# A change to a kernel

A Trainium2 kernel in raw Bass for eight cores. Each change is traced through the code before it is run; then its result is given, and at the end why.

## The inputs

From the reference program:

~~~python
D_MODEL = 1024
BATCH = 1
SEQ = 1024
DEPTH = 1
CHUNK = 64
MEM_LEN = 256
Q_BLOCK = 128
FOX_HEADS = 8
FOX_HEAD_DIM = 64
FOX_WIDTH = FOX_HEADS * FOX_HEAD_DIM
FORGET_BIAS = 2.0
SSM_GROUP = 16
SSM_WIDTH = 512
SSM_GROUPS = SSM_WIDTH // SSM_GROUP
SSM_STATE = 64
DT_MIN = 1e-3
DT_MAX = 1e-1
CA_HEADS = 8
CA_HEAD_DIM = 64
CA_WIDTH = CA_HEADS * CA_HEAD_DIM
CA_LEFT_CHUNKS = 8
CA_BAND = (CA_LEFT_CHUNKS + 1) * CHUNK
REL_MIN = -(CHUNK - 1)
REL_MAX = 4 * CHUNK
N_REL = REL_MAX - REL_MIN + 1
N_BRANCH = 3
XA_HEADS = 4
XA_HEAD_DIM = D_MODEL // XA_HEADS
D_FF = 2816
CONV_WIDTH = 3
DN_ALPHA = (2 * DEPTH) ** 0.25
DN_BETA = (8 * DEPTH) ** -0.25
LN_EPS = 1e-5
NEG_INF = -1e30
_SPLITS = (FOX_WIDTH, FOX_WIDTH, FOX_WIDTH, FOX_HEADS, SSM_WIDTH,
           CA_WIDTH, CA_WIDTH, CA_WIDTH, D_MODEL, D_MODEL, D_MODEL)
N_IN = sum(_SPLITS)
kernel_name = "hybrid_fox_s5_chunkattn_deepnorm"
~~~

The reference program's inputs, by name, type and shape, before any split over the cores:

~~~text
x: float32 [1, 1024, 1024]
mem: float32 [1, 256, 1024]
w_in: float32 [1, 1024, 6664]
b_in: float32 [1, 6664]
ssm_lambda_re: float32 [1, 32, 64]
ssm_lambda_im: float32 [1, 32, 64]
ssm_log_dt: float32 [1, 32]
ssm_b_re: float32 [1, 32, 64, 16]
ssm_b_im: float32 [1, 32, 64, 16]
ssm_c_re: float32 [1, 32, 16, 64]
ssm_c_im: float32 [1, 32, 16, 64]
ssm_d: float32 [1, 512]
ca_rel_bias: float32 [1, 8, 320]
w_fox_o: float32 [1, 512, 1024]
w_ssm_glu: float32 [1, 512, 2048]
w_ca_o: float32 [1, 512, 1024]
w_o: float32 [1, 1024, 1024]
xa_wq: float32 [1, 1024, 1024]
xa_wkv: float32 [1, 1024, 2048]
xa_wo: float32 [1, 1024, 1024]
ffn_w_up: float32 [1, 1024, 5632]
ffn_conv_w: float32 [1, 3, 2816]
ffn_conv_b: float32 [1, 2816]
ffn_w_down: float32 [1, 2816, 1024]
ln_g: float32 [1, 3, 1024]
ln_b: float32 [1, 3, 1024]
~~~

## The kernel

This version passes the check below. Parts that the changes do not touch are left out, as marked.

~~~python
from contextlib import ExitStack
import concourse.bass as bass
from concourse import mybir
F32 = mybir.dt.float32
F32R = mybir.dt.float32r
BF16 = mybir.dt.bfloat16
ALU = mybir.AluOpType
ACT = mybir.ActivationFunctionType
AXX = mybir.AxisListType.X
CORES = 8
P = 128
D = 1024
S = 1024
KD = D // P
HALF = 512
HD = 64
HEADS = 8
PAIRS = HEADS // 2
# ... lines 19 to 29 left out
MEM = 256
# ... lines 31 to 46 left out
PC = 4 * 256
STAGES = (("su", 2), ("fk", 2), ("fv", 2), ("ck", 2), ("cv", 2), ("fq", 2), ("cq", 2), ("gs", 4),
          ("glu", 4), ("gate", 8), ("foxo", 2), ("cao", 2), ("km", 4), ("wo", 4), ("vm", 3), ("xq", 4),
          ("vl", 1), ("xo", 4),
# ... lines 51 to 58 left out
PAIR_LIST = []
for _name, _count in STAGES[5:]:
    if _name in ("glu", "foxo", "cao"):
        PAIR_LIST += [(_name, j, [2 * SLOT0[_name] + j]) for j in range(2 * _count)]
    elif _name == "down":
        PAIR_LIST += [(_name, j, [2 * SLOT0[_name] + 6 * j + h for h in range(6)]) for j in range(4)]
    else:
        PAIR_LIST += [(_name, j, [2 * (SLOT0[_name] + j), 2 * (SLOT0[_name] + j) + 1])
                      for j in range(_count)]
PAIR0 = {}
for _m, (_name, _j, _) in enumerate(PAIR_LIST):
    PAIR0.setdefault(_name, _m)
PAIR_PIECE = {m: pcs for m, (_, _, pcs) in enumerate(PAIR_LIST)}
STAGE_PAIRS = {n: [m for m, (s, _, _) in enumerate(PAIR_LIST) if s == n] for n, _ in STAGES[5:]}
SLOT_END = {q // 2: m for m, pcs in PAIR_PIECE.items() for q in pcs}
def ring_place(q):
    return q % RING
EXTRA_HOMES = ((7, PAIR0["cao"]), (8, PAIR0["km"] - 1), (9, PAIR0["km"] - 1), (10, PAIR0["km"] - 1), (11, PAIR0["km"] - 1),
               (12, PAIR0["vl"]), (13, PAIR0["xo"]))
def homes():
    place, gate = {n: n % RAW_A for n in range(NA)}, {}
    free = [(-1, b) for b in range(7)] + sorted((m, b) for b, m in EXTRA_HOMES)
    for n in range(NA, N_SLOTS):
        gate[n], place[n] = free.pop(0)
        free = sorted(free + [(SLOT_END[n], place[n])])
    return place, gate
HOME, HOME_GATE = homes()
def pair_bank(m):
    name, j, _ = PAIR_LIST[m]
    if name == "vl":
        return 2
    if name in ("gs", "glu", "gate", "foxo", "cao"):
        return (2, 4, 5)[m % 3]
    if name in ("up", "down"):
        return 4 + (m - PAIR0["up"]) % 4
    return 4 + m % 2
# ... lines 95 to 100 stand in the diff
    return sum((PAIR_LIST[k][0] in ACT_EMPTIES) == act for k in range(m + 1))
X_BANK, XT_BANK, XV_BANK = (0, 1, 4, 5, 6), (7, 6), (0, 1)
CK_CHUNK = CAK // 2
BLOCKS = [(0, "u", 0, b) for b in range(NPB)] + [(f // 2, "o", f, 0) for f in range(4)]
BLOCKS += [(1, "u", 1, b) for b in range(NPB)]
OUTER = 6
OWN0, U1 = NPB, NPB + 4
SU_BLOCKS = len(BLOCKS)
for _s in range(2):
    BLOCKS += [(SLOT0["fk"] + _s, "fk", 2 * _s + f, c) for f in range(2) for c in range(2)]
for _s in range(2):
    BLOCKS += [(SLOT0["fv"] + _s, "fv", _s, b) for b in range(8)]
for _s in range(2):
    BLOCKS += [(SLOT0["ck"] + _s, "ck", 2 * _s + f, c) for f in range(2) for c in range(2)]
for _s in range(2):
    BLOCKS += [(SLOT0["cv"] + _s, "cv", _s, b) for b in range(6)]
FIRST = {}
for _j, (_s, _, _, _) in enumerate(BLOCKS):
    FIRST.setdefault(_s, _j)
N_BLOCKS = len(BLOCKS)
SPLIT_AFTER = {FIRST.get(_s + 1, N_BLOCKS) - 1: _s for _s in range(1, NA)}
SPLIT_AFTER[U1 + 2] = 0
def block_bank(j):
# ... lines 124 to 132 left out
for _t, _b in enumerate([1, 1, 2, 2, 3, 3] + [4, 4, 5, 6, 7, 8, 9, 10, 10, 11]):
# ... lines 134 to 136 left out
UNITS = [("fox", -1)] + [("fox", h) for h in range(HEADS)] + [("ca", -1)] + [("ca", h) for h in range(HEADS)]
N_UNITS = len(UNITS)
STEPS = [[0]] + [[2 * i + 1, 2 * i + 2] for i in range(PAIRS)]
STEPS += [[HEADS + 1 + u for u in step] for step in STEPS]
FIRST_FILL = STAGE_PAIRS["gs"][0]
_gs, _glu, _gate, _foxo = (STAGE_PAIRS[n] for n in ("gs", "glu", "gate", "foxo"))
# ... lines 143 to 147 left out
B_COL = {"fk": 0, "ck": 4, "fv": 8, "cv": 12, "su": 16, "fq": 20, "cq": 24, "gate": 28}
# ... lines 149 to 152 left out
HW = P // PAIRS
MB_RING = 4
def gate_tile(m):
    stage, j, _ = PAIR_LIST[m]
# ... lines 157 to 169 left out
def hybrid_layer(nc, xT, x_own, memT, w_slots, w_ff, b_ff, b_cols, su_bias, valid_u, valid_k, fox_halo_mask,
                 ca_mask, ca_halo_mask, halo_on, g_row, b_row, back_count, lam_re, lam_im, log_dt, b_re, b_im, c_re, c_im,
                 ssm_d, rel, rel_halo, conv, ln_cols, cum_scratch, out):
    with ExitStack() as ctx:
        sem = lambda name: ctx.enter_context(nc.semaphore(name))
        base, KB = 16512, 1024
        def at(name, kb, cols, dt=F32):
            return nc.alloc_sbuf_tensor_at(name, [P, cols], dt, offset=base + int(kb * KB))
        XH, XL = at("XH", 0, KD * NX, F32R), at("XL", 32.25, KD * NX, F32R)
        WH, WL = at("WH", 80.5, RING * PC, F32R), at("WL", 96.5, RING * PC, F32R)
        KTF, VF = at("KTF", 112.5, PAIRS * S), at("VF", 128.5, 8 * HALF)
        KTC, VC = at("KTC", 144.5, PAIRS * CAK), at("VC", 155.5, 6 * HALF)
# ... lines 182 to 189 left out
        UTOK = at("UTOK", 144.5625, NPB * HALF)
        WF = at("WF", 159, KD * FFC, F32R)
        MG_ = at("MAGS", 136.5, ST * P)
        R12 = at("R12", 159, 2 * ST * 2 * NPB)
        ZZ = at("ZZ", 161, 2 * ST * NPB)
        SS = at("SS", 162.5, 2 * ST * NPB)
        HT_ = at("HORNER", 164, 2 * ST * NPB)
        IDN, ONES = at("IDN", 184, P), at("ONES", 184.5, P)
        IDB, CMB = at("IDB", 185, P, BF16), at("CMB", 185.25, P, BF16)
        BC, WARM = at("BC", 185.5, 52), at("WARM", 185.71875, 1)
        CONV, LNC = at("CONV", 185.75, FF_TILES * 4), at("LNC", 186.125, 4 * KD)
        DC = at("DC", 186.375, 8)
        MX = at("MX", 186.5, 8)
        UOWN = at("UOWN", 186.5625, PAIRS * OWN)
        PRM = at("PRM", 188.625, ST * NPRM)
        SP = at("SP", 189.75, 24 * ST)
        BT, CT = at("BT", 191.25, 4 * 256), at("CT", 195.25, ST * 64)
        BP = at("BP", 199.25, 2 * 512)
        GT = at("GT", 203.25, 2 * 448)
        VK8 = at("VK8", 203.25, S)
        VROW, SUB = at("VROW", 203.25, PRIOR), at("SUB", 191.25, HALF)
        VROWR, SUBH, SUBL = at("VROWR", 161, PRIOR, F32R), at("SUBH", 193.25, HALF, F32R), at("SUBL", 164.5, HALF, F32R)
        BACKN = at("BACKN", 167, P)
# ... lines 213 to 220 stand in the diff
        SBH = at("SBH", 40.25, S)
        MBH, MBT = at("MBH", 171.625, S), at("MBT", 175.75, S)
        HT = at("HT", 48.25, 2 * P)
        GATES = at("GATES", 49.5, 24 * OWN)
        TG = at("TG", 62, 2 * 2 * OWN)
        QF, QC = at("QF", 175.75, PAIRS * OWN), at("QC", 177.8125, PAIRS * OWN)
        OF, OC = at("OF", 179.875, PAIRS * OWN), at("OC", 181.9375, PAIRS * OWN)
        XRES = at("XRES", 167.5, KD * OWN)
        QBD = {"fox": at("QBDF", 205.3125, PAIRS * HW), "ca": at("QBDC", 205.8125, PAIRS * HW)}
        CAM, CAMH = at("CAM", 188.75, CAQ), at("CAMH", 191.25, CAH)
# ... lines 231 to 236 stand in the diff
        MXX = at("MXX", 56, 4 * (XH_HEADS + 1))
        SXH, HTX = at("SXH", 41.25, MEM), at("HTX", 42.25, 2 * 8)
        QBX = at("QBX", 42.5, 64)
        XF = at("XF", 44.5, KD * OWN)
        LNT = at("LNT", 49.5, 4 * OWN)
        HP = at("HP", 112.5, FF_TILES * QN)
        CV, GL = at("CV", 62, 2 * QN), at("GL", 63, 2 * QN)
# ... lines 244 to 249 stand in the diff
        v4 = lambda t, k, c, n: t[:, :].rearrange("p (k c n) -> p k c n", k=k, c=c)
        xh, xl = v3(XH, KD, NX), v3(XL, KD, NX)
        oxp, hp = v3(OXP, KD, OWN), v3(HP, FF_TILES, QN)
        gates, tg = v3(GATES, 24, OWN), v4(TG, 2, 2, OWN)
        uown, qf, qc, of, oc = (v3(t, PAIRS, OWN) for t in (UOWN, QF, QC, OF, OC))
        rt, sq, xf, qx, mgd, xres = (v3(t, KD, OWN) for t in (RT, SQ, XF, QX, MGD, XRES))
        ktf, ktc, vf, vc = v3(KTF, PAIRS, S), v3(KTC, PAIRS, CAK), v3(VF, 8, HALF), v3(VC, 6, HALF)
        pt = v4(PT, 2, 8, OWN)
        vt = v4(VT, ST, 2, VN)
        utok = v3(UTOK, NPB, HALF)
        pair_out = lambda m, w=OWN: bank(PAIR_BANK[m])[:, 0:2 * w].rearrange("p (f n) -> p f n", f=2)
        def wh(q):
            return WH[:, ring_place(q) * PC:(ring_place(q) + 1) * PC]
        def wl(q):
            return WL[:, ring_place(q) * PC:(ring_place(q) + 1) * PC]
        def loads_before(n):
            return sum(HOME[k] == HOME[n] for k in range(1, n + 1))
        def raw_piece(q):
            return RAWS[HOME[q // 2]][:, q % 2 * PC:(q % 2 + 1) * PC]
        params, wff_loaded, sub_loaded = sem("params_loaded"), sem("ff_weights_loaded"), sem("su_bias_loaded")
        sub_hi, sub_lo = sem("su_bias_hi"), sem("su_bias_lo")
        xraw = [sem(f"x_loaded{k}") for k in range(KD)]
        x_hi, x_lo, wff_hi, wff_lo = sem("x_hi"), sem("x_lo"), sem("ff_hi"), sem("ff_lo")
        raw = [sem(f"w_loaded{b}") for b in range(len(RAWS))]
        w0_hi, w0_lo, w_hi, w_lo = sem("w_first_hi"), sem("w_first_lo"), sem("w_hi"), sem("w_lo")
        rates, ff_lo = sem("rates_loaded"), sem("forget_remainders")
        pair_done, pr_act, pr_dve = sem("pair_done"), sem("pair_emptied_by_act"), sem("pair_emptied_by_dve")
        pool_set, wff_clear, consts = sem("pool_set"), sem("ff_weights_cleared"), sem("consts_built")
        su, sa = sem("setup_dve"), sem("setup_act")
        ff_done, cum_out = sem("forget_logits_done"), sem("cum_stored")
        blk_done, blk_free = sem("block_done"), sem("block_copied")
        bt_turned, bt_copied = sem("bt_turned"), sem("bt_copied")
        mags, tt_ready, tt_turned, tj_copied = (sem("magnitudes"), sem("table_ready"), sem("table_turned"),
                                                sem("table_copied"))
        g_done, g_mult, g_used, h0 = sem("g_done"), sem("g_mult"), sem("g_used"), sem("start_state")
        bu, turned, yadd, scanned, back, h_ready, ch, y_done = (
            sem("scan_" + n) for n in ("bu", "turned", "yadd", "scanned", "back", "state", "ch", "y_done"))
        xres_loaded = sem("own_x_loaded")
        qbd_ready = sem("q_halo_ready")
        glu_sig = sem("glu_sigmoid")
        masks_in, halo_in, halo_ready, ca_ready = (sem("chunk_masks_loaded"), sem("halo_bias_loaded"),
                                                   sem("halo_bias_ready"), sem("ca_bias_ready"))
        mb_fox = [sem(f"fox_rows{b}") for b in range(MB_RING)]
        mb_ca = [sem(f"ca_bias{b}") for b in range(MB_RING)]
        halo_clear = sem("halo_bias_cleared")
        s_ready, s_sum, nmax, exp_done, rsum, p_ready = (sem("att_" + n) for n in (
            "scores", "summed", "nmax", "exp", "rsum", "p_ready"))
        t_ready, t_copied, ht_copied, pv, o_copied = (sem("att_" + n) for n in (
            "turned", "t_copied", "halo_cols", "pv", "o_copied"))
        ffs, ffa, cum_ready, b_ready = (sem("forget_logs"), sem("forget_softplus"), sem("cum_ready"),
# ... lines 300 to 305 stand in the diff
                                               "scaled", "masked")} for k in range(2)]
        ln3 = {n: sem("ln3_" + n) for n in ("params", "turned", "copied", "stats", "step", "sqrt", "ready",
                                              "normed", "scaled", "shifted")}
        xa = {n: sem("xa_" + n) for n in ("q_halo", "s", "max", "nmax", "exp", "rsum", "p", "t", "copied",
                                          "halo_cols", "pv", "out")}
        conv_step, gelu_done = sem("conv_step"), sem("gelu_done")
        out_stored = sem("out_stored")
        spv = lambda j: SP[:, ST * j:ST * j + ST]
        def last_block(n):
            return FIRST.get(n + 1, N_BLOCKS) - 1
        def split_hi(act, q):
            n, h = divmod(q, 2)
            if h == 0:
                act.wait_ge(raw[HOME[n]], 16 * loads_before(n))
                if q >= RING:
                    act.wait_ge(blk_done, last_block(n - RING // 2) + 1)
            act.activation(wh(q), raw_piece(q), ACT.Copy).then_inc(w_hi, 1)
        def split_lo(eng, q):
            eng.wait_ge(w_hi, q - 1)
            eng.tensor_tensor(wl(q), raw_piece(q), wh(q).bitcast(F32), ALU.subtract).then_inc(w_lo, 1)
        def wait_lo(eng, q):
            eng.wait_ge(w_lo, q - 1)
        wf = v3(WF, KD, FFC)
        w0_slice = lambda t, k: t(k // 4)[:, k % 4 * 256:k % 4 * 256 + 256]
        def emptied(m):
            return (pr_act if PAIR_LIST[m][0] in ACT_EMPTIES else pr_dve), emptied_count(m)
        def wait_banks(eng, m):
            if PAIR_BEFORE[m] is not None:
                eng.wait_ge(*emptied(PAIR_BEFORE[m]))
# ... lines 335 to 340 stand in the diff
            dst = pair_out(m)
            nk = x.shape[1]
            wait_banks(pe, m)
            wait_loaded(pe, m)
            for f in range(2):
                for k in range(nk):
                    if ready and f == 0 and k % 4 == 0:
                        pe.wait_ge(*ready(k // 4))
                    w = raw_piece(PAIR_PIECE[m][k // 4])
                    c0 = k % 4 * 256 + f * P
                    mm = pe.matmul(dst[:, f, :], w[:, c0:c0 + P], x[:, k, :], start=(k == 0), stop=(k == nk - 1))
            mm.then_inc(pair_done, 1)
        def pe_su_bias(pe, j):
            _, _, a, b = BLOCKS[j]
            for part in (SUBH, SUBL):
                mm = pe.matmul(bank(block_bank(j))[:, 0:256], VROWR[32:33, P * b:P * b + P],
                               part[32:33, 256 * a:256 * a + 256], start=False, stop=(part is SUBL))
            mm.then_inc(blk_done, 1)
        def pe_first(pe):
            pe.wait_ge(wff_lo, 1)
            for k in range(KD):
                pe.wait_ge(x_lo, k + 1)
                for x_ in (xh, xl):
# ... lines 364 to 378 left out
        def pe_own(pe, j):
            s, _, a, _ = BLOCKS[j]
            if j == OWN0 + 2:
                pe.wait_ge(raw[HOME[1]], 16)
            pe.wait_ge(blk_free, bank_before(j) + 1)
            for k in range(KD):
                w = raw_piece(2 * s + k // 4)
# ... lines 386 to 389 left out
        def pe_block(pe, j):
# ... lines 391 to 395 left out
            dst = bank(block_bank(j))
            for k in range(KD):
                q, kk = 2 * s + k // 4, k % 4
                if kind in ("u", "fv", "cv"):
                    p0 = {"u": P * b, "fv": K0 + P * b, "cv": CA0 + (64 + P * (b - 1) if b else 0)}[kind]
                    w = slice(kk * 256, kk * 256 + 256)
                    for x_, w_ in ((xh, wh), (xh, wl), (xl, wh)):
                        mm = pe.matmul(dst[:, 0:256], x_[:, k, p0:p0 + P], w_(q)[:, w],
                                       start=(k == 0 and x_ is xh and w_ is wh),
                                       stop=(k == KD - 1 and x_ is xl and kind != "u"))
                else:
                    p0, n = {"fk": (K0 + HALF * b, HALF),
                             "ck": (CA0 + CK_CHUNK * b, CK_CHUNK)}[kind]
                    w = slice(kk * 256 + a % 2 * P, kk * 256 + a % 2 * P + P)
                    for i, (w_, x_) in enumerate(((wh, xh), (wh, xl), (wl, xh))):
                        mm = pe.matmul(dst[:, 0:n], w_(q)[:, w], x_[:, k, p0:p0 + n],
# ... lines 412 to 416 left out
        def act_block(act, j):
# ... lines 418 to 420 left out
            if kind in ("u", "fv", "cv"):
                dst = {"u": utok, "fv": vf, "cv": vc}[kind][:, b, 256 * a:256 * a + 256]
                act.activation(dst, src[:, 0:256], ACT.Copy).then_inc(blk_free, 1)
            else:
                dst, n, scale, col = {"o": (uown[:, a, :], OWN, 1.0, "su"),
# ... lines 426 to 429 left out
                act.activation(dst, src[:, 0:n], ACT.Identity, bias=BC[:, c:c + 1],
# ... lines 431 to 456 left out
        def pe_scan_in(pe, k):
            i, tau = divmod(k, 4)
            r = slice(32 * tau, 32 * tau + 32)
# ... lines 460 to 516 left out
        def pool_scan(pool, k):
            if k < ST:
# ... lines 519 to 524 left out
                pool.tensor_tensor(YG[:, g + OWN:g + 2 * OWN], t4(3), t4(2), ALU.subtract).then_inc(yadd, 1)
            if k:
# ... lines 527 to 532 left out
                pool.tensor_tensor(HH[:, h:h + OWN], p4(0), p4(1), ALU.subtract)
                pool.tensor_tensor(HH[:, h + OWN:h + 2 * OWN], p4(2), p4(3), ALU.add).then_inc(h_ready, 1)
        head_index = lambda u: u - 1 if UNITS[u][0] == "fox" else u - 2
        unit_of_head = lambda v: v + 1 if v < HEADS else v + 2
        score_col = lambda u: 0 if UNITS[u][1] < 0 or UNITS[u][1] % 2 == 0 else 6 * HALF
        turn_bank = lambda u, g: bank(score_col(u) // HALF + g)
        def halo_rows(t, r):
            q, e = divmod(r, 2)
            return t[HEADS * q + e:HEADS * q + HEADS:2, :]
        def prob_tile(u):
            return SBH[:, :] if UNITS[u][1] < 0 else SB[:, head_index(u) % 2 * S:(head_index(u) % 2 + 1) * S]
        def pe_scores(pe, step):
            units = STEPS[step]
# ... lines 546 to 548 left out
            if step:
                pe.wait_ge(t_copied, 2 * units[0])
            if step == 1:
                pe.wait_ge(y_done, PAIRS)
            if h < 0:
                pe.wait_ge(qbd_ready, 1 if kind == "fox" else 2)
                for c in range(0, n, HALF):
                    w = min(HALF, n - c)
                    for p in range(PAIRS):
                        g = slice(HW * p, HW * p + HW)
# ... lines 559 to 563 left out
            for c in range(0, n, HALF):
                w = min(HALF, n - c)
                last = c + w == n
                for u in units:
                    r = slice(HD * (UNITS[u][1] % 2), HD * (UNITS[u][1] % 2) + HD)
# ... lines 569 to 577 left out
        def pe_turn(pe, u, g):
# ... lines 579 to 581 left out
            for i, (col, _) in enumerate(turns(u)[g]):
                mm = pe.transpose(turn_bank(u, g)[:, i * P:(i + 1) * P], src[:, col:col + P], IDN[:, :])
            mm.then_inc(t_ready, 1)
        def act_turn(act, u, g):
# ... lines 586 to 590 left out
            if h < 0:
                c0 = (0 if kind == "fox" else P) + 16 * b0
                act.activation(HT[:, c0:c0 + 16 * n].rearrange("p (b g r) -> p b g r", g=PAIRS, r=4),
                               src.rearrange("p b (g r) -> p b g r", r=HW)[:, :, :, 0:4],
                               ACT.Copy).then_inc(t_copied, 1)
            else:
                i = head_index(u) // 2
                if i and g == 0:
                    act.wait_ge(pv, 2 * i)
                act.activation(pt[:, h % 2, b0:b0 + n, HALO:OWN], src, ACT.Copy).then_inc(t_copied, 1)
        def pool_halo_cols(pool, i):
            fox = i < PAIRS
            pool.wait_ge(t_copied, 2 if fox else 2 * (HEADS + 2))
            if i:
                pool.wait_ge(pv, 2 * i)
            c0, n, b0 = (0, 8, 0) if fox else (P, 4, 1)
            src = HT[:, c0 + 16 * b0:c0 + 16 * (b0 + n)].rearrange("p (b g q e) -> p g e b q", g=PAIRS, q=HALO, e=2)
            pool.tensor_copy(pt[:, :, 0:n, 0:HALO], src[:, i % PAIRS]).then_inc(ht_copied, 1)
        def pe_values(pe, step):
            units = STEPS[step]
# ... lines 611 to 618 left out
            first = HT[0:64, P:P + 16].rearrange("p (g q e) -> p g q e", g=PAIRS, q=HALO)
            for b in range(8 if kind == "fox" else 6):
                for u in units:
                    h = UNITS[u][1]
                    hh = h % 2
                    rows, cols = slice(HD * hh, HD * hh + HD), slice(HD * h, HD * h + HD)
# ... lines 625 to 641 left out
                    if last:
                        mm.then_inc(pv, 1)
        def act_values(act, step):
            units = STEPS[step]
# ... lines 646 to 649 left out
            act.wait_ge(pv, 2 * i + 2)
            dst, c = (of, B_COL["fv"] + p) if kind == "fox" else (oc, B_COL["cv"] + p)
            act.activation(dst[:, p, :], bank(3)[:, 0:OWN], ACT.Identity,
                           bias=BC[:, c:c + 1]).then_inc(o_copied, 1)
        def dve_rowmax(dve, u):
# ... lines 655 to 659 left out
            else:
# ... lines 661 to 663 left out
                else:
                    dve.wait_ge(ca_ready, v - HEADS + 1)
# ... lines 666 to 686 left out
        def pe_sums(pe, dst, src, w, ready, done):
            pe.wait_ge(*ready)
            for k in range(KD):
                mm = pe.matmul(dst[:, 0:w], ONES[:, :], src[:, k, :], start=(k == 0), stop=(k == KD - 1))
            mm.then_inc(done, 1)
        halves_of = lambda h: slice(4 * h, 4 * h + 4)
# ... lines 693 to 702 left out
        def dve_ln_begin(dve, which, x, w):
            ln = lns[which]
            dve.wait_ge(ln["mean"], 1)
            for h in range(2):
                dve.tensor_tensor(x[:, halves_of(h), :], x[:, halves_of(h), :],
                                  bank(0)[:, 0:w].unsqueeze(1).to_broadcast([P, 4, w]),
                                  ALU.subtract).then_inc(ln["centred"], 1)
# ... lines 710 to 752 left out
        def dve_ln_mask(dve):
            ln = lns[1]
            for h in range(2):
                ks = halves_of(h)
                dve.wait_ge(*((ln["scaled"], 4) if h else (ln["scaled0"], 1)))
                dve.tensor_scalar(xf[:, ks, 0:HALO], xf[:, ks, 0:HALO], DC[:, 6:7], None,
                                  ALU.mult).then_inc(ln["masked"], 1)
        ptx = v4(PTX, 2, 2, OWN)
        km, vm = v3(KM, KD, MEM), v3(VM, 2, D)
        x_rows = lambda u: slice(0, 2 * XH_HEADS) if u == 0 else slice(0, P)
        x_prob = lambda u: SXH[:, :] if u == 0 else SX[:, (u - 1) * MEM:u * MEM]
        x_col = lambda r, j, u: MXX[r, j * (XH_HEADS + 1) + u:j * (XH_HEADS + 1) + u + 1]
        def pe_x_scores(pe, u):
# ... lines 766 to 768 left out
            for c in chunks:
                q = QBX[:, 8 * c:8 * c + 8] if u == 0 else qx[:, c, HALO:OWN]
                mm = pe.matmul(bank(X_BANK[u])[x_rows(u), 0:MEM], q, km[:, c, :], start=(c == chunks[0]),
                               stop=(c == chunks[-1]))
            mm.then_inc(xa["s"], 1)
        def dve_x_max(dve, u):
            r = x_rows(u)
            dve.wait_ge(xa["s"], u + 1)
            dve.reduce_max(x_col(r, 0, u), bank(X_BANK[u])[r, 0:MEM], AXX).then_inc(xa["max"], 1)
            dve.wait_ge(xa["max"], u + 1)
            dve.tensor_scalar(x_col(r, 1, u), x_col(r, 0, u), -1.0, None, ALU.mult).then_inc(xa["nmax"], 1)
        def act_x_exp(act, u):
            r = x_rows(u)
            act.wait_ge(xa["nmax"], u + 1)
            act.activation(x_prob(u)[r, :], bank(X_BANK[u])[r, 0:MEM], ACT.Exp, bias=x_col(r, 1, u),
# ... lines 784 to 800 left out
        def act_x_turn(act, u):
            src = bank(XT_BANK[u % 2])[:, 0:2 * P].rearrange("p (b q) -> p b q", q=P)
            act.wait_ge(xa["t"], u + 1)
            if u == 0:
                act.activation(HTX[:, :].rearrange("p (b q) -> p b q", b=2), src[:, :, 0:2 * XH_HEADS],
                               ACT.Copy).then_inc(xa["copied"], 1)
            else:
                if u >= 3:
                    act.wait_ge(xa["pv"], u - 2)
                act.activation(ptx[:, (u - 1) % 2, :, HALO:OWN], src, ACT.Copy).then_inc(xa["copied"], 1)
        x_out = lambda h: bank(XV_BANK[h % 2]).rearrange("p (c n) -> p c n", c=2)[:, :, 0:OWN]
        def pe_x_values(pe, h):
# ... lines 813 to 816 left out
            if h == XH_HEADS - 1:
                pe.wait_ge(*emptied(PAIR0["vl"]))
            for c2 in range(2):
                f0 = (2 * h + c2) * P
                for c in range(2):
                    mm = pe.matmul(x_out(h)[:, c2, :], vm[:, c, f0:f0 + P], ptx[:, h % 2, c, :],
                                   start=(c == 0), stop=(c == 1))
            mm.then_inc(xa["pv"], 1)
        def act_x_values(act, h):
            act.wait_ge(xa["pv"], h + 1)
            act.activation(oxp[:, 2 * h:2 * h + 2, :], x_out(h), ACT.Copy).then_inc(xa["out"], 1)
# ... lines 828 to 835 left out
        def act_residual(act):
            for h in range(2):
                act.wait_ge(ln3["turned"], h + 1)
                act.activation(XFT[:, h * HALF:(h + 1) * HALF], bank(2 + h), ACT.Copy).then_inc(ln3["copied"], 1)
        def pe_down(pe, m):
            wait_banks(pe, m)
            wait_loaded(pe, m)
            dst = bank(PAIR_BANK[m])[:, 0:256]
            for k in range(FF_TILES):
                pe.wait_ge(*emptied(STAGE_PAIRS["up"][k]))
                w = raw_piece(PAIR_PIECE[m][k // 4])
                mm = pe.matmul(dst, hp[:, k, :], w[:, k % 4 * 256:(k % 4 + 1) * 256], start=(k == 0),
                               stop=(k == FF_TILES - 1))
            mm.then_inc(pair_done, 1)
        def dve_down(dve, m):
            j = m - PAIR0["down"]
# ... lines 852 to 858 left out
        def dve_rows(dve, chain):
            dve.wait_ge(ln3["stats"], 4)
            chain(dve.bn_aggr(STATS[:, 24:26], STATS[:, 0:24]))
            dve.tensor_scalar(stat(2), stat(1), LN_EPS, None, ALU.add).then_inc(ln3["step"], 1)
# ... lines 863 to 874 left out
        def act_rows(act):
            act.wait_ge(ln3["step"], 1)
# ... lines 877 to 889 left out
        def _(sp_):
            def load(n):
# ... lines 892 to 899 left out
                elif HOME_GATE[n] >= 0:
                    sp_.wait_ge(pair_done, HOME_GATE[n] + 1)
                elif HOME[n] < RAW_A:
                    for h in range(2):
                        wait_lo(sp_, 2 * (NA - RAW_A + HOME[n]) + h)
                elif HOME[n] < 4:
# ... lines 906 to 908 left out
                sp_.dma_start(RAWS[HOME[n]][:, :], w_slots[n]).then_inc(raw[HOME[n]], 16)
            for k in range(KD):
                sp_.dma_start(XRAW[:, k * NX:(k + 1) * NX], xT[k]).then_inc(xraw[k], 16)
                c0 = k * 256
                sp_.dma_start(RAWS[HOME[0]][:, c0:c0 + 256], w_slots[0][:, c0:c0 + 256]).then_inc(xraw[k], 16)
# ... lines 914 to 921 left out
        def _(pool):
# ... lines 923 to 943 left out
            for dst, src in small:
                pool.dma_start(dst, src).then_inc(params, 16)
            pool.wait_ge(cum_ready, 1)
            pool.dma_start(cum_scratch, FFE[0:8, :]).then_inc(cum_out, 16)
            for k in range(ST + 1):
# ... lines 949 to 952 left out
                if k == MBH_TILES:
# ... lines 954 to 956 left out
                    for r in range(4):
                        pool.dma_start(MBH[r:P:HW, :], cum_scratch[r % 2:HEADS:2, :]).then_inc(halo_in, 16)
# ... lines 959 to 965 left out
            pool.wait_ge(y_done, PAIRS)
# ... lines 967 to 974 left out
            def rows(v):
# ... lines 976 to 978 left out
                if v < HEADS:
                    pool.dma_start(MB[b][:, :], cum_scratch[v:v + 1, :].partition_broadcast(P)).then_inc(mb_fox[b], 16)
                else:
                    pool.dma_start(MB[b][:, 0:CAQ], rel[v - HEADS]).then_inc(mb_ca[b], 16)
            def mask_rows(v):
                b = v % MB_RING
                pool.wait_ge(masks_in, 80)
                pool.wait_ge(mb_ca[b], 16 * ((v - HEADS) // MB_RING + 1))
# ... lines 987 to 989 left out
            for i in range(HEADS):
                pool_halo_cols(pool, i)
                for v in range(2 * i + MB_RING, min(2 * i + MB_RING + 2, 2 * HEADS)):
# ... lines 993 to 997 left out
                elif i == 1:
# ... lines 999 to 1001 left out
                    pool.dma_start(MRAW[:, :].rearrange("p (k t) -> p k t", k=KD),
                                   memT.rearrange("k p t -> p k t")).then_inc(mem_loaded, 16)
                for v in range(2 * i + 2, 2 * i + 4):
                    if HEADS <= v < 2 * HEADS:
                        mask_rows(v)
            pool.wait_ge(pv, 2 * HEADS)
# ... lines 1008 to 1011 left out
            pool.wait_ge(*emptied(PAIR0["xq"] + 3))
# ... lines 1013 to 1015 left out
            for h in range(XH_HEADS):
                pool.wait_ge(xa["copied"], 1)
                if h >= 2:
                    pool.wait_ge(xa["pv"], h - 1)
# ... lines 1020 to 1022 left out
            for dst, src in ((GROW, g_row), (BROW, b_row)):
                pool.dma_start(dst[:, :], src.partition_broadcast(P)).then_inc(ln3["params"], 16)
# ... lines 1025 to 1027 left out
        def _(act):
            act.dma_start(WFF[:, :], w_ff).then_inc(wff_loaded, 16)
            for dst, src in ((SP[:, 0:16], lam_re), (SP[:, 16:32], lam_im), (SP[:, 32:48], log_dt)):
                act.dma_start(dst, src).then_inc(rates, 16)
# ... lines 1032 to 1035 left out
            act.activation(wf[:, :, 0:8], v3(WFF, KD, 8), ACT.Copy).then_inc(wff_hi, 1)
            for k in range(KD):
                act.wait_ge(xraw[k], 32)
                act.activation(xh[:, k, :], XRAW[:, k * NX:(k + 1) * NX], ACT.Copy).then_inc(x_hi, 1)
                act.activation(w0_slice(wh, k), w0_slice(raw_piece, k), ACT.Copy).then_inc(w0_hi, 1)
# ... lines 1041 to 1052 left out
            act.activation(SUBH[32:33, :], SUB[32:33, :], ACT.Copy).then_inc(sub_hi, 1)
            act.activation(VROWR[32:33, :], VROW[32:33, :], ACT.Copy).then_inc(sub_hi, 1)
# ... lines 1055 to 1069 left out
            def copy_bt():
                for c in range(2):
                    act.wait_ge(bt_turned, c + 1)
                    act.activation(BT[:, c * HALF:(c + 1) * HALF], bank(6 + c), ACT.Copy).then_inc(bt_copied, 1)
            def copy_table(n):
                g = TABLE_GROUPS - 1 - n
                act.wait_ge(tt_turned, n + 1)
                act.activation(TJ[:, g * HALF:(g + 1) * HALF], bank(4 + n % 4), ACT.Copy).then_inc(tj_copied, 1)
# ... lines 1078 to 1089 left out
            act.wait_ge(y_done, PAIRS)
            act.activation(UOWN[:, :], UOWN[:, :], ACT.Gelu_apprx_tanh).then_inc(y_act, 1)
            def after_pair(m):
                stage, j, _ = PAIR_LIST[m]
                two = slice(2 * j, 2 * j + 2)
# ... lines 1095 to 1097 left out
                ps = pair_out(m, 256 if stage in ("km", "vm", "vl") else OWN)
# ... lines 1099 to 1113 left out
                    if j >= 2:
                        act.wait_ge(*emptied(m - 2))
                    act.activation(tg[:, j % 2, 0, :], ps[:, 1, :], ACT.Tanh, scale=0.5).then_inc(glu_sig, 1)
                elif stage == "km":
                    act.activation(km[:, two, :], ps, ACT.Copy, scale=0.0625).then_inc(pr_act, 1)
                elif stage == "xq":
                    act.activation(qx[:, two, :], ps, ACT.Copy).then_inc(pr_act, 1)
                else:
                    c = j + (len(STAGE_PAIRS["vm"]) if stage == "vl" else 0)
                    act.activation(vm[:, :, c * 256:(c + 1) * 256], ps, ACT.Copy).then_inc(pr_act, 1)
            for m in STAGE_PAIRS["fq"] + STAGE_PAIRS["cq"]:
                after_pair(m)
            act_exp(act, 0)
            after_pair(FIRST_FILL)
            for step, (before, behind) in enumerate(FILL):
                for u in STEPS[step]:
                    act_turn(act, u, 0)
                    act_turn(act, u, 1)
                for m in before:
                    after_pair(m)
                if step + 1 < len(STEPS):
                    for u in STEPS[step + 1]:
                        act_exp(act, u)
# ... lines 1137 to 1146 stand in the diff
                    act_ln_sqrt(act, 0, OWN)
                    act_ln_scale(act, 0, rt, xf, OWN)
            for m in STAGE_PAIRS["xq"]:
                after_pair(m)
            for u in range(XH_HEADS + 1):
                act_x_exp(act, u)
            for u in range(XH_HEADS + 1):
                act_x_turn(act, u)
                if u >= 2:
                    act_x_values(act, u - 2)
                if u == 2:
                    after_pair(PAIR0["vl"])
            act_x_values(act, XH_HEADS - 1)
            act_ln_begin(act, 1, rt, sq, OWN)
            act_ln_sqrt(act, 1, OWN)
            act_ln_scale(act, 1, rt, xf, OWN)
            for i, m in enumerate(STAGE_PAIRS["up"]):
                if i == 2:
                    act_residual(act)
                act.wait_ge(conv_step, 4 * i + 4)
                act.activation(GL[:, i % 2 * QN:(i % 2 + 1) * QN], CV[:, i % 2 * QN:(i % 2 + 1) * QN],
                               ACT.Gelu_apprx_tanh).then_inc(gelu_done, 1)
            act.activation(WARM[:, :], DC[:, 5:6], ACT.Sqrt)
            act_rows(act)
        @block.tensor
        def _(pe):
# ... lines 1173 to 1208 left out
            for m in STAGE_PAIRS["fq"] + STAGE_PAIRS["cq"]:
                pe_pair(pe, m, xres)
            def filler(m):
                stage = PAIR_LIST[m][0]
                if stage == "glu":
                    pe.wait_ge(y_act, 1)
                    pe_pair(pe, m, uown)
                elif stage == "foxo":
                    pe.wait_ge(o_copied, PAIRS)
                    pe_pair(pe, m, of)
                elif stage == "cao":
                    pe.wait_ge(o_copied, 2 * PAIRS)
                    pe_pair(pe, m, oc)
                else:
                    pe_pair(pe, m, xres)
            pe.wait_ge(blk_free, N_BLOCKS)
            pe_scores(pe, 0)
            filler(FIRST_FILL)
            pe.wait_ge(*emptied(PAIR0["cq"] + 1))
            for step, (before, behind) in enumerate(FILL):
                for u in STEPS[step]:
                    pe_turn(pe, u, 0)
                    pe_turn(pe, u, 1)
                for m in before:
                    filler(m)
                if step + 1 < len(STEPS):
                    pe_scores(pe, step + 1)
                pe_values(pe, step)
                for m in behind:
# ... lines 1238 to 1256 stand in the diff
                pe_pair(pe, m, mgd, lambda i: (merged, 2 * i + 2))
            for j, m in enumerate(STAGE_PAIRS["vm"]):
                memory_pair(m)
                if j == 0:
                    pe_sums(pe, bank(0), rt, OWN, emptied(PAIR0["wo"] + 3), lns[0]["mean"])
                elif j == 1:
                    pe_variance(pe, 0, sq, OWN)
            for m in STAGE_PAIRS["xq"]:
                pe_pair(pe, m, xf, lambda i: (lns[0]["scaled"], 4) if i else (lns[0]["scaled0"], 1))
            pe.wait_ge(*emptied(PAIR0["xq"] + 3))
            for u in range(XH_HEADS + 1):
                pe_x_scores(pe, u)
            memory_pair(PAIR0["vl"])
            for u in range(XH_HEADS + 1):
                pe_x_turn(pe, u)
                if u >= 2:
                    pe_x_values(pe, u - 2)
            pe_x_values(pe, XH_HEADS - 1)
            pe.wait_ge(xa["out"], XH_HEADS)
            for m in STAGE_PAIRS["xo"]:
                pe_pair(pe, m, oxp)
            pe_ln(pe, 1, rt, sq, OWN, emptied(PAIR0["xo"] + 3))
            for i, m in enumerate(STAGE_PAIRS["up"]):
# ... lines 1280 to 1282 left out
            for m in STAGE_PAIRS["down"]:
                pe_down(pe, m)
        @block.vector
        def _(dve):
# ... lines 1287 to 1301 left out
            TT(wf[:, :, 32:40], v3(WFF, KD, 8), wf[:, :, 0:8].bitcast(F32), ALU.subtract).then_inc(wff_lo, 1)
# ... lines 1303 to 1336 left out
            def doubled(m):
# ... lines 1338 to 1340 left out
                TT(E(0, m), v(16), v(17), ALU.subtract)
                link(STT(E(1, m), c, 2.0, s, ALU.mult, ALU.mult))
                unit(E(0, m), E(1, m))
            for k in range(KD):
                dve.wait_ge(x_hi, k + 1)
                TT(xl[:, k, :], XRAW[:, k * NX:(k + 1) * NX], xh[:, k, :].bitcast(F32),
                   ALU.subtract).then_inc(x_lo, 1)
                dve.wait_ge(w0_hi, k + 1)
                TT(w0_slice(wl, k), w0_slice(raw_piece, k), w0_slice(wh, k).bitcast(F32),
                   ALU.subtract).then_inc(w0_lo, 1)
# ... lines 1351 to 1361 left out
            TT(SUBL[32:33, :], SUB[32:33, :], SUBH[32:33, :].bitcast(F32), ALU.subtract).then_inc(sub_lo, 1)
# ... lines 1363 to 1393 left out
            link(TT(v(16), v(16), v(17), ALU.subtract))
# ... lines 1395 to 1399 left out
            for c, (x1, x2, op) in enumerate(((br, bi, ALU.subtract), (bi, br, ALU.add))):
                TT(t3(BTMP[:, 0:256]), x2, gb(20), ALU.mult)
                link(TT(t3(BBAR[:, c * 256:(c + 1) * 256]), x1, gb(19), ALU.mult))
                for g in range(2):
                    r = slice(64 * g, 64 * g + 64)
# ... lines 1405 to 1411 left out
            def phases():
                dve.memset(vt[:, :, 0, 0:1], 1.0)
                link(dve.memset(vt[:, :, 1, 0:1], 0.0))
                for m in range(8):
# ... lines 1416 to 1421 left out
                    link(TT(vt[:, :, 0, n0:n0 + n], tmp(0), tmp(1), ALU.subtract))
# ... lines 1423 to 1425 left out
            def table_rows():
                dve.wait_ge(mags, 1)
                table, magnitude = v4(TT_, ST, 2, P), v3(MG_, ST, P)
                TT(table[:, :, 0, :], magnitude, vt[:, :, 0, 0:P], ALU.mult)
                TT(table[:, :, 1, :], magnitude, vt[:, :, 1, 0:P], ALU.mult).then_inc(tt_ready, 1)
            def forget_sums():
                link(TS(FFB[0:8, :], FFB[0:8, :], 0.0, None, ALU.min))
                dve.wait_ge(ffa, 2)
                link(TT(FFB[0:8, :], FFB[0:8, :], FFE[0:8, :], ALU.subtract))
                link(dve.tensor_tensor_scan(FFE[0:8, :], DC[0:8, 5:6].to_broadcast([8, S]),
                                            FFB[0:8, :], 0.0, ALU.mult, ALU.subtract))
                TT(FFE[0:8, :], FFE[0:8, :], VK8[0:8, :], ALU.add).then_inc(cum_ready, 1)
            def start_state():
# ... lines 1439 to 1446 left out
                link(TT(z(1), r(1, 0), r(0, 1), ALU.subtract))
                TT(tmp(0), z(0), last(0), ALU.mult)
                link(TT(tmp(1), z(1), last(1), ALU.mult))
                link(TT(s(0), tmp(0), tmp(1), ALU.subtract))
# ... lines 1451 to 1456 left out
                for n in range(1, NPB):
# ... lines 1458 to 1461 left out
                    TT(v(9), v(9), v(10), ALU.subtract)
# ... lines 1463 to 1486 left out
            def after_pair(m):
                stage, j, _ = PAIR_LIST[m]
                two = slice(2 * j, 2 * j + 2)
# ... lines 1490 to 1496 left out
                if stage == "glu":
                    g, t = gates[:, 8 + j, :], tg[:, j % 2, 0, :]
                    dve.wait_ge(glu_sig, j + 1)
                    if j == 0:
                        dve.wait_ge(*emptied(STAGE_PAIRS["gs"][-1]))
# ... lines 1502 to 1504 left out
                elif stage == "foxo":
                    g = gates[:, two, :]
                    if j == 0:
                        dve.wait_ge(*emptied(STAGE_PAIRS["gate"][-1]))
# ... lines 1509 to 1511 left out
                elif stage == "cao":
# ... lines 1513 to 1516 left out
                elif stage == "wo":
                    STT(rt[:, two, :], xres[:, two, :], DOUBLED * ALPHA, ps, ALU.mult, ALU.add).then_inc(pr_dve, 1)
                else:
                    STT(rt[:, two, :], xf[:, two, :], ALPHA, ps, ALU.mult, ALU.add).then_inc(pr_dve, 1)
            def halo_queries(kind, q):
                dve.wait_ge(*emptied(PAIR0["fq" if kind == "fox" else "cq"] + 1))
                for h in range(HEADS):
                    p, hh = divmod(h, 2)
                    r = slice(HD * hh, HD * hh + HD)
                    cp = dve.tensor_copy(QBD[kind][r, HW * p + hh:HW * p + hh + 3:2], q[r, p, 0:HALO])
                cp.then_inc(qbd_ready, 1)
            dve.wait_ge(pool_set, 2)
            for kind, q in (("fox", qf), ("ca", qc)):
                halo_queries(kind, q)
            dve_rowmax(dve, 0)
            dve_normalise(dve, 0)
            after_pair(FIRST_FILL)
            for step, (before, behind) in enumerate(FILL):
                for m in before:
                    after_pair(m)
                if step + 1 < len(STEPS):
                    for u in STEPS[step + 1]:
                        dve_rowmax(dve, u)
                    for u in STEPS[step + 1]:
# ... lines 1541 to 1554 stand in the diff
                after_pair(m)
            for u in range(XH_HEADS + 1):
                dve_x_max(dve, u)
            for u in range(XH_HEADS + 1):
                dve_x_normalise(dve, u)
            for m in STAGE_PAIRS["xo"]:
                after_pair(m)
            dve_ln_begin(dve, 1, rt, OWN)
            dve_ln_end(dve, 1, rt, xf, OWN, chain)
            dve_ln_mask(dve)
            for i, m in enumerate(STAGE_PAIRS["up"]):
                ps = pair_out(m)
                cv = CV[:, i % 2 * QN:(i % 2 + 1) * QN]
                tap = lambda n: CONV[:, 4 * i + n:4 * i + n + 1]
                wait_pair(dve, m)
                for n in range(3):
                    x_ = ps[:, 0, 2 - n:2 - n + QN]
                    if n == 0:
                        ins = TS(cv, x_, tap(2), tap(3), ALU.mult, ALU.add)
                    else:
                        ins = STT(cv, x_, tap(2 - n), cv, ALU.mult, ALU.add)
                    ins.then_inc(conv_step, 1 if n < 2 else 2)
                    if n < 2:
                        dve.wait_ge(conv_step, 4 * i + n + 1)
                dve.wait_ge(gelu_done, i + 1)
                TT(hp[:, i, :], GL[:, i % 2 * QN:(i % 2 + 1) * QN], ps[:, 1, HALO:OWN], ALU.mult).then_inc(pr_dve, 1)
            for m in STAGE_PAIRS["down"]:
                after_pair(m)
            dve_rows(dve, chain)
def kernel(**inputs):
# ... lines 1585 to 1593 left out
    def piece(w, k, c):
# ... lines 1595 to 1597 left out
        return full.reshape(4, P, 256).transpose(1, 0, 2).reshape(P, PC)
# ... lines 1599 to 1601 left out
    mats = {"foxo": g["w_fox_o"][0], "cao": g["w_ca_o"][0], "wo": g["w_o"][0], "km": kv[:, :D], "vm": kv[:, D:], "vl": kv[:, D + 3 * 256:],
            "xq": g["xa_wq"][0], "xo": g["xa_wo"][0], **{n: w for n, (w, _) in part.items()}}
    pieces = []
    for name, count in STAGES:
# ... lines 1606 to 1610 left out
        elif name in ("foxo", "cao"):
# ... lines 1612 to 1618 left out
    w_slots = np.stack(pieces).reshape(N_SLOTS, 2, P, PC).transpose(0, 2, 1, 3).reshape(N_SLOTS, P, 2 * PC)
# ... lines 1620 to 1624 left out
    halo_pos = np.repeat(np.arange(PRIOR, PRIOR + HALO), HEADS)
    ca_keys, halo_keys = np.arange(NX - CAQ, NX), np.arange(CA0, CA0 + CAH)
    shared = {
        "memT": g["mem"][0].T.reshape(KD, P, MEM), "w_slots": w_slots,
# ... lines 1629 to 1647 left out
    for c in range(CORES):
# ... lines 1649 to 1655 left out
        arrays = {
            **shared, "xT": window.reshape(KD, P, NX), "x_own": window[:, PRIOR:].reshape(KD, P, OWN),
            "valid_u": (token[:PRIOR] >= 0).astype(f32).reshape(1, -1),
            "valid_k": np.tile(hide(token[K0:] >= 0), (HEADS, 1)),
# ... lines 1660 to 1672 left out
~~~

## The check

Each version is built for the chip and then run in the instruction-level simulator with its race detector on. The run must end, and the outputs must be finite and agree with the reference within bounds. A version can fail by a data race, a semaphore race, a deadlock, NaN or inf, wrong values, a read of memory that it has not written, or a refusal by the build. The simulator fills memory that was never written with NaN and refuses most reads of bytes that still belong to an earlier tile.

## Change 1, to the kernel above

~~~diff
--- before.py
+++ after.py
@@ -95,6 +95,10 @@
 PAIR_BANK = [pair_bank(m) for m in range(len(PAIR_LIST))]
 PAIR_BEFORE = [max((k for k in range(m) if PAIR_BANK[k] == PAIR_BANK[m]), default=None)
                for m in range(len(PAIR_LIST))]
+RAW_KB = (64.5, 72.5, 80.5, 96.5, 88.5, 104.5, 0, 8, 175.75, 189, 133.5, 141.5, 197, 16)
+MEM_PAIRS = STAGE_PAIRS["km"] + STAGE_PAIRS["vm"] + STAGE_PAIRS["vl"]
+MEM_SLOT = {m: PAIR_PIECE[m][0] // 2 for m in MEM_PAIRS}
+MEM_SPLIT_STEP = PAIRS + 1
 ACT_EMPTIES = ("fq", "cq", "gs", "gate", "km", "vm", "vl", "xq")
 def emptied_count(m):
     act = PAIR_LIST[m][0] in ACT_EMPTIES
@@ -213,8 +217,7 @@
         WFF = at("WFF", 207.25, 64)
         T4, YG = at("T4", 199.25, 4 * OWN), at("YG", 201.3125, 4 * OWN)
         P4, HH = at("P4", 203.375, 4 * OWN), at("HH", 205.4375, 4 * OWN)
-        RAWS = [at(f"RAW{b}", kb, 2048) for b, kb in enumerate(
-            (64.5, 72.5, 80.5, 96.5, 88.5, 104.5, 0, 8, 175.75, 189, 133.5, 141.5, 197, 16))]
+        RAWS = [at(f"RAW{b}", kb, 2048) for b, kb in enumerate(RAW_KB)]
         SB = at("SB", 16, 2 * S)
         MB = [at(f"MB{b}", kb, S) for b, kb in enumerate((24, 28, 8, 12))]
         PT = at("PT", 32, 2 * 8 * OWN)
@@ -231,6 +234,8 @@
         MGD = at("MGD", 112.5, KD * OWN)
         RT, SQ = at("RT", 125, KD * OWN), at("SQ", 129.25, KD * OWN)
         MRAW = at("MRAW", 197, KD * MEM)
+        MH, ML = at("MH", 116.75, KD * MEM, F32R), at("ML", 197, KD * MEM, F32R)
+        WKH = [at("WKH0", 149.5, 2048, F32R), at("WKH1", 32, 2048, F32R)]
         KM, VM = at("KM", 157.5, KD * MEM), at("VM", 16, 2 * D)
         QX, OXP = at("QX", 24.25, KD * OWN), at("OXP", 28.5, KD * OWN)
         SX, PTX = at("SX", 57, XH_HEADS * MEM), at("PTX", 39, 2 * 2 * OWN)
@@ -244,6 +249,7 @@
         YT, XFT = at("YT", 149.5, D), at("XFT", 153.5, D)
         GROW, BROW = at("GROW", 157.5, D), at("BROW", 161.5, D)
         STATS = at("STATS", 56.25, 4 * 6 + 8)
+        WKL = {HOME[n]: at(f"WKL{n}", RAW_KB[HOME[n]], 2048, F32R) for n in MEM_SLOT.values()}
         PS = ctx.enter_context(nc.psum_tensor("PS", [P, 8 * HALF], F32))
         bank = lambda b: PS[:, b * HALF:(b + 1) * HALF]
         v3 = lambda t, k, n: t[:, :].rearrange("p (k n) -> p k n", k=k)
@@ -300,6 +306,7 @@
                                         sem("b_matrices"))
         y_act = sem("ssm_gelu")
         merged, mem_loaded = sem("merged"), sem("mem_loaded")
+        mem_hi, mem_lo, wk_hi, wk_lo = sem("mem_hi"), sem("mem_lo"), sem("kv_weights_hi"), sem("kv_weights_lo")
         dv = sem("dve_chain")
         lns = [{n: sem(f"ln{k}_{n}") for n in ("mean", "centred", "squared", "var", "veps", "sqrt", "rstd",
                                                "normed0", "normed", "scaled0",
@@ -335,6 +342,34 @@
         def wait_loaded(pe, m):
             for n in sorted({q // 2 for q in PAIR_PIECE[m]}):
                 pe.wait_ge(raw[HOME[n]], 16 * loads_before(n))
+        def act_mem_split(act):
+            act.wait_ge(mem_loaded, 16)
+            act.wait_ge(pv, HEADS)
+            for h in range(2):
+                c = slice(h * 4 * MEM, (h + 1) * 4 * MEM)
+                act.activation(MH[:, c], MRAW[:, c], ACT.Copy).then_inc(mem_hi, 1)
+        def dve_mem_split(dve):
+            for h in range(2):
+                c = slice(h * 4 * MEM, (h + 1) * 4 * MEM)
+                dve.wait_ge(mem_hi, h + 1)
+                dve.tensor_tensor(ML[:, c], MRAW[:, c], MH[:, c].bitcast(F32), ALU.subtract).then_inc(mem_lo, 1)
+        def act_kv_split(act, i):
+            n = MEM_SLOT[MEM_PAIRS[i]]
+            act.wait_ge(raw[HOME[n]], 16 * loads_before(n))
+            if i >= 2:
+                act.wait_ge(pair_done, MEM_PAIRS[i - 2] + 1)
+            else:
+                act.wait_ge(pv, 2 * HEADS)
+            for h in range(2):
+                c = slice(h * PC, (h + 1) * PC)
+                act.activation(WKH[i % 2][:, c], RAWS[HOME[n]][:, c], ACT.Copy).then_inc(wk_hi, 1)
+        def dve_kv_split(dve, i):
+            n = MEM_SLOT[MEM_PAIRS[i]]
+            for h in range(2):
+                c = slice(h * PC, (h + 1) * PC)
+                dve.wait_ge(wk_hi, 2 * i + h + 1)
+                dve.tensor_tensor(WKL[HOME[n]][:, c], RAWS[HOME[n]][:, c], WKH[i % 2][:, c].bitcast(F32),
+                                  ALU.subtract).then_inc(wk_lo, 1)
         def wait_pair(eng, m):
             eng.wait_ge(pair_done, m + 1)
         def pe_pair(pe, m, x, ready=None):
@@ -1137,10 +1172,17 @@
                 act_values(act, step)
                 for m in behind:
                     after_pair(m)
-            for m in STAGE_PAIRS["cao"] + STAGE_PAIRS["km"] + STAGE_PAIRS["wo"]:
+                if step == MEM_SPLIT_STEP:
+                    act_mem_split(act)
+            act_kv_split(act, 0)
+            act_kv_split(act, 1)
+            for i, m in enumerate(STAGE_PAIRS["km"]):
                 after_pair(m)
+                act_kv_split(act, i + 2)
             for j, m in enumerate(STAGE_PAIRS["vm"]):
                 after_pair(m)
+                if j < 2:
+                    act_kv_split(act, j + 6)
                 if j == 0:
                     act_ln_begin(act, 0, rt, sq, OWN)
                 elif j == 1:
@@ -1238,19 +1280,24 @@
                     filler(m)
             for m in STAGE_PAIRS["cao"]:
                 filler(m)
-            mraw = v3(MRAW, KD, MEM)
+            mh, ml = v3(MH, KD, MEM), v3(ML, KD, MEM)
             def memory_pair(m):
                 dst = pair_out(m, 256)
+                i = MEM_PAIRS.index(m)
+                whi, wlo = WKH[i % 2], WKL[HOME[MEM_SLOT[m]]]
                 wait_banks(pe, m)
-                wait_loaded(pe, m)
                 for f in range(2):
+                    fs = slice(f * P, (f + 1) * P)
                     for k in range(KD):
-                        w = raw_piece(PAIR_PIECE[m][k // 4])[:, k % 4 * 256:(k % 4 + 1) * 256]
-                        fs = slice(f * P, (f + 1) * P)
-                        a, b = (w[:, fs], mraw[:, k, :]) if PAIR_LIST[m][0] == "km" else (mraw[:, k, fs], w)
-                        mm = pe.matmul(dst[:, f, :], a, b, start=(k == 0), stop=(k == KD - 1))
+                        if f == 0 and k % 4 == 0:
+                            pe.wait_ge(wk_lo, 2 * i + k // 4 + 1)
+                        ks = slice(k * 256, (k + 1) * 256)
+                        for t, (w, x) in enumerate(((whi, mh), (whi, ml), (wlo, mh))):
+                            a, b = ((w[:, ks][:, fs], x[:, k, :]) if PAIR_LIST[m][0] == "km"
+                                    else (x[:, k, fs], w[:, ks]))
+                            mm = pe.matmul(dst[:, f, :], a, b, start=(k == 0 and t == 0), stop=(k == KD - 1 and t == 2))
                 mm.then_inc(pair_done, 1)
-            pe.wait_ge(mem_loaded, 16)
+            pe.wait_ge(mem_lo, 2)
             for m in STAGE_PAIRS["km"]:
                 memory_pair(m)
             for m in STAGE_PAIRS["wo"]:
@@ -1541,14 +1588,23 @@
                         dve_normalise(dve, u)
                 for m in behind:
                     after_pair(m)
+                if step == MEM_SPLIT_STEP:
+                    dve_mem_split(dve)
             for m in STAGE_PAIRS["cao"]:
                 after_pair(m)
-            for m in STAGE_PAIRS["km"] + STAGE_PAIRS["wo"]:
+                if m - PAIR0["cao"] in (0, 2):
+                    dve_kv_split(dve, (m - PAIR0["cao"]) // 2)
+            for i in range(2, 6):
+                dve_kv_split(dve, i)
+            for m in STAGE_PAIRS["wo"]:
                 after_pair(m)
             for j, m in enumerate(STAGE_PAIRS["vm"]):
                 after_pair(m)
+                if j == 1:
+                    dve_kv_split(dve, 7)
                 if j == 0:
                     dve_ln_begin(dve, 0, rt, OWN)
+                    dve_kv_split(dve, 6)
                 elif j == 1:
                     dve_ln_end(dve, 0, rt, xf, OWN, chain)
             for m in STAGE_PAIRS["xq"]:
~~~

### Trace

1. The hunks in order.
 - `RAW_KB`, `MEM_PAIRS`, `MEM_SLOT` and `MEM_SPLIT_STEP` (PAIRS + 1 = 5) are new; `RAWS` keeps its offsets.
 - New tiles, 8 KiB each: `MH` 116.75, `ML` 197 (over `MRAW`), `WKH0` 149.5, `WKH1` 32, and `WKL` over the raw homes of the memory slots, all F32R.
 - Four semaphores: `mem_hi`, `mem_lo`, `wk_hi`, `wk_lo`.
 - ACT: memory split after step 5; kv splits 0 and 1, then i+2 after each km, then 6 and 7 in vm; `after_pair` for cao and wo goes.
 - PE: `memory_pair` does three products and waits on `wk_lo`; `wait_loaded` and the `mem_loaded` wait go.
 - DVE: splits among cao, before wo, and in vm.

2. Pair and slot numbers. From `STAGES`: fq 0-1, cq 2-3, gs 4-7, glu 8-15, gate 16-23, foxo 24-27, cao 28-31, km 32-35, wo 36-39, vm 40-42, xq 43-46, vl 47, xo 48-51. Slots: fq starts at 10, km 34-37, wo 38-41, vm 42-44, xq 45-48, vl 49. Running `homes()` by hand, with homes 0-6 free at -1: km slots get homes 3, 4, 5, 6 with gates 21, 22, 23, 25. wo gets 0, 7, 1, 2 with gates 27, 28, 29, 31. vm gets 8, 9, 10 at gate 31. xq gets 11, 3, 4, 5 at gates 31-34. vl gets home 6 at gate 35.

3. Do the kv loads come in time for ACT? Split 4 (slot 42, home 8) follows `after_pair` of km2 and needs gate 31, the last cao. Split 7 (slot 49) follows vm1 and needs gate 35, km3. Every gate of a load up to that slot is an already reachable pair, so no cycle arises there.

4. `MH`: bytes 116.75 to 124.75 KiB. `KTF` spans 112.5 to 128.5, the fox keys. `act.wait_ge(pv, HEADS)` asks for 8. A step with two heads gives two (`act.wait_ge(pv, 2 * i + 2)`), so 8 is met after fox step 4, and the fox scores precede those values on PE. The Trainium skill's TensorE page says matmuls complete in program order. `MGD` has 8*130*4 = 4160 bytes if OWN is 130 (HALO 2, from the two-element halo copies), ending at 116.5625. `RT` starts at 125. `HP` (112.5) is written in "up", after vl on PE. Closed.

5. `ML` over `MRAW`: `dve.tensor_tensor(ML[:, c], MRAW[:, c], MH[:, c].bitcast(F32), ...)` writes exactly the elements it reads, after `mem_hi` h+1, so ACT has read that half. `tensor_tensor` has no two-port mode that would reorder halves. Next user is home 12 at 197, gated by `(12, PAIR0["vl"])`, so `pair_done` 48. Last reader of `ML` is vl. Closed.

6. Can ACT hang at `act.wait_ge(mem_loaded, 16)` at the end of step 5? Pool issues the load inside its i loop. Before it stands `elif i == 1:` and then left-out lines, so the exact trip is not certain from the print. At i = 1 it needs `pv` 2. At i = 4 it needs `t_copied` 20, met by the turns of unit 9 (step 5), and `pv` 8; both come before ACT's wait. Only i of 5 or more would need `pv` 10, from step 6. The printed guard is `i == 1`; nothing printed points to 5.
 DVE's `dve_mem_split` waits `mem_hi` after its own step-6 normalise and rowmax, of which ACT's step-6 exponentials need the rowmax, so DVE does not hold ACT up.

7. `WKH0` 149.5 to 157.5 overlaps `KTC` and `VC`; `WKH1` 32 to 40 overlaps `PT`. First writes: splits 0 and 1 wait `pv` 16, the last attention values. Pool's halo columns into `PT` precede those values, as PE reads them. Reuse: split i waits `pair_done` of `MEM_PAIRS[i - 2]`, the last reader of that tile on PE, which itself waited for DVE's `wk_lo`. i = 2 waits 33, i = 4 waits 35, i = 7 waits 42. Closed.

8. Late tenants of `WKH1`: `PTX` starts at 39, and `OXP` runs from 28.5 to 32.5625; both overlap it while vl is pending. PE issues `memory_pair(PAIR0["vl"])` before any `pe_x_turn`. ACT writes `ptx` after `xa["t"]`, Pool's halo part after `xa["copied"]` 1, and `oxp` after `xa["pv"]`. Each follows a PE instruction later than vl, and matmuls finish in order. `YT` and `XFT` over `WKH0`: vm2 (i = 6) is its last reader; `XFT` is written in "up". `KM` starts at 157.5, where `WKH0` ends.

9. `WKL` in place on the raw homes: DVE waits `wk_hi` 2i+h+1, raised after ACT read that half. PE waits `wk_lo` 2i+k//4+1. The half h covers columns h*1024 on, and k*256 for k 0-3 lies in half 0, k 4-7 in half 1. First pair: 1, 2; middle i = 4: 9, 10; last i = 7: 15, 16. Increments: ACT 2*8 = 16, DVE 2*8 = 16. A reload of the home waits `pair_done`. The semaphore `raw` is at exactly the count waited for, since the next load is gated by that pair. One producer each, in order.

10. Deadlock over the three streams. DVE: cao0, split 0, cao1, cao2, split 1, cao3, splits 2-5, wo. ACT's splits 0 and 1 come right after `act_values`, needing only `pv` 16 and raw homes 3 and 4. Cao3 on PE (bank (2,4,5)[31%3] = 4) needs cao0 emptied, done before split 0. km0 (bank 4) needs cao3 emptied by DVE, done before split 2, and `wk_lo` 2. ACT split 2 follows km0, split 3 km1, split 4 km2, split 5 km3. DVE's split 3 gives km3 its `wk_lo` 8 before DVE stops at split 4. wo2 (bank 4) waits for wo0 emptied, after split 5, which depends only on km3. No cycle.
 In vm: vm0 needs `wk_lo` 10, given. DVE `dve_ln_begin` waits the mean, issued after vm0, then split 6, for which ACT needs vm0. ACT's `act_ln_begin` comes after its split 6, and `centred` is raised before DVE's split 6. vm1 on PE needs `wk_lo` 12. ACT split 7 waits vm1, then DVE split 7, then `dve_ln_end`; ACT's sqrt comes after its split 7. vm2 needs `wk_lo` 14. Closed.

11. Dropped calls. cao and wo are outside `ACT_EMPTIES`, and the final `else` on ACT would write `vm`, so ACT had nothing to do there; the early return itself is in left-out lines. The dropped `wait_loaded` is carried by ACT's `raw` wait through `wk_hi` and `wk_lo`; `mem_loaded` likewise through `mem_lo` 2.

12. Operands and values. All matmul pairs are F32R with F32R, produced by ACT Copy or DVE, the pattern of `wh` and `wl`. Each f accumulates 24 products with one start and one stop; group f = 1 starts after f = 0 finished, so clearing the bank's bits does no harm (the Trainium skill's PSUM page). Output is 512 fp32, one bank. hi*hi + hi*lo + lo*hi is close to fp32. Four extra semaphores leave the visible count near 155, below 256.

13. Weighing. No fault follows from the printed lines. The riskiest new access is `WKH1` under `PTX` and `OXP`, closed by PE issuing vl before any turn and by `xa["t"]`. The remaining doubt is the left-out lines before the `MRAW` load, which could only matter as a hang. The forecast is a pass.

Verdict before the run: it passes the check (chance of passing: 85 in 100).

### Result

The version passed the check.

## Why change 1 passed

A near version deadlocked:

~~~text
DeadlockException: Deadlock detected!
simulate(): machine quiescent with 75 timeline(s) still parked — deadlock:
  core 0 I-1208: parked on SemWait { wait: SyncWait { sync_type: semaphore, id: 210, ant_name: Some("ln0_veps"), wait_mode: sem_ge_imm, wait_value: Some(1), wait_reg: None }, receive_overhead_ns: 8 }
  core 0 I-318: parked on SemWait { wait: SyncWait { sync_type: semaphore, id: 137, ant_name: Some("pair_done"), wait_mode: sem_ge_imm, wait_value: Some(44), wait_reg: None }, receive_overhead_ns: 0 }
[cut]
~~~

From that version to this one:

~~~diff
--- before.py
+++ after.py
@@ -1601,8 +1601,9 @@
             for j, m in enumerate(STAGE_PAIRS["vm"]):
                 after_pair(m)
+                if j == 1:
+                    dve_kv_split(dve, 7)
                 if j == 0:
                     dve_ln_begin(dve, 0, rt, OWN)
-                if j < 2:
-                    dve_kv_split(dve, j + 6)
+                    dve_kv_split(dve, 6)
                 elif j == 1:
                     dve_ln_end(dve, 0, rt, xf, OWN, chain)
~~~

The easiest place to break was the DVE `vm` loop, where the splits are added beside an existing `if j == 0` / `elif j == 1` chain. This version puts `dve_kv_split(dve, 7)` under its own earlier `if j == 1:` and split 6 inside the `j == 0` arm. So `elif j == 1: dve_ln_end(...)` still belongs to `if j == 0:` and runs on the second trip.

The near version wrote `if j < 2: dve_kv_split(dve, j + 6)` just before that `elif`. The `elif` then hung on `j < 2`, which is true at j = 1, and `dve_ln_end(dve, 0, ...)` was never issued. The deciding rule comes from the code: Python binds an `elif` to the `if` above it. The message shows a wait for `ln0_veps` at 1, likely the one in `act_ln_sqrt`. It also shows `pair_done` at 44: pair 43 is the first `xq`, which needs `lns[0]["scaled0"]`, so it cannot finish. Likely the parked load is the one that reuses home 11.

The order is also safe. ACT's split 7 waits for `pair_done` 42 and comes before its `act_ln_sqrt`, so DVE can finish split 7 and then start `dve_ln_end`.

On a chip. No chip run of this version is shown, and a pass in the simulator leaves that open.

The trace in hindsight. The forecast was right. Step 10 decided it: it placed "DVE split 7, then `dve_ln_end`", though without quoting the `elif` that makes the call happen. Recounted: home gates 21, 22, 23, 25 for `km` and 35 for `vl`; reuse waits 33, 35, 42; last `wk_lo` 16.

Step 12's count near 155 holds, but its margin against 256 is thinner than stated. The message gives `pair_done` id 137 and `ln0_veps` 210, which fits ids from 100, so the last is likely 254.

Step 6 rested on the left-out lines before the `MRAW` load, and step 11 partly on an unseen return. The clean run settles both for the simulator.

To carry over. When a call is added next to an `if`/`elif` chain in one engine's loop, check which `if` each `elif` now belongs to, and that every semaphore another engine awaits is still raised on that trip.
